# Down-projection tail: early operand sums for the fifth product, deeper weight lead, moved residual reloads, and a pinned, staggered final normalisation

A Trainium2 kernel in Tile, reviewed for correctness before it was run.

## The reference

~~~python
import math
import jax, jax.numpy as jnp
from jax import lax
import numpy as np
D_MODEL = 1024
BATCH = 1
SEQ = 1024
DEPTH = 1
N_DIFF_HEADS = 4
DIFF_HEAD_DIM = 64
DIFF_WIDTH = N_DIFF_HEADS * 2 * DIFF_HEAD_DIM
N_MLA_HEADS = 4
MLA_NOPE_DIM = 128
MLA_ROPE_DIM = 64
MLA_QK_DIM = MLA_NOPE_DIM + MLA_ROPE_DIM
MLA_V_DIM = 128
MLA_Q_RANK = 384
MLA_KV_RANK = 256
MLA_WIDTH = N_MLA_HEADS * MLA_V_DIM
MIX_WIDTH = DIFF_WIDTH + MLA_WIDTH
IN_WIDTH = 3 * DIFF_WIDTH + MLA_Q_RANK + MLA_KV_RANK + MLA_ROPE_DIM
IN_SPLITS = [DIFF_WIDTH, 2 * DIFF_WIDTH, 3 * DIFF_WIDTH,
             3 * DIFF_WIDTH + MLA_Q_RANK, 3 * DIFF_WIDTH + MLA_Q_RANK + MLA_KV_RANK]
D_FF = -(-8 * D_MODEL // (3 * 256)) * 256
N_MOD = 6
Q_BLOCK = 128
ROPE_THETA = 10000.0
EPS = 1e-6
kernel_name = "hybrid_diffattn_mla_adaln_block"
def rms_norm(x, g):
    xf = x.astype(jnp.float32)
    y = xf * lax.rsqrt(jnp.mean(xf * xf, axis=-1, keepdims=True) + EPS)
    return (y * g.astype(jnp.float32)).astype(x.dtype)
def apply_rope(x, cos, sin):
    half = x.shape[-1] // 2
    x1, x2 = x[..., :half], x[..., half:]
    return jnp.concatenate([x1 * cos - x2 * sin, x1 * sin + x2 * cos], axis=-1)
def _scores(q, k, start, end, scale):
    s = jnp.einsum('bqhd,bkhd->bhqk', q[:, start:end], k[:, :end],
                   preferred_element_type=jnp.float32)
    return s * scale
def diff_attention(q1, q2, k1, k2, v, lam, slopes):
    S = q1.shape[1]
    scale = DIFF_HEAD_DIM ** -0.5
    outs = []
    for start in range(0, S, Q_BLOCK):
        end = start + Q_BLOCK
        rel = jnp.arange(start, end)[:, None] - jnp.arange(end)[None, :]
        causal = rel >= 0
        alibi = -slopes[:, None, None] * rel.astype(jnp.float32)[None]
        s1 = jnp.where(causal, _scores(q1, k1, start, end, scale) + alibi, -jnp.inf)
        s2 = jnp.where(causal, _scores(q2, k2, start, end, scale) + alibi, -jnp.inf)
        p = jax.nn.softmax(s1, axis=-1) - lam * jax.nn.softmax(s2, axis=-1)
        outs.append(jnp.einsum('bhqk,bkhd->bqhd', p.astype(v.dtype), v[:, :end]))
    return jnp.concatenate(outs, axis=1)
def causal_attention(q, k, v, scale):
    S = q.shape[1]
    outs = []
    for start in range(0, S, Q_BLOCK):
        end = start + Q_BLOCK
        causal = (jnp.arange(start, end)[:, None] - jnp.arange(end)[None, :]) >= 0
        s = jnp.where(causal, _scores(q, k, start, end, scale), -jnp.inf)
        p = jax.nn.softmax(s, axis=-1)
        outs.append(jnp.einsum('bhqk,bkhd->bqhd', p.astype(v.dtype), v[:, :end]))
    return jnp.concatenate(outs, axis=1)
def hybrid_mixer(h, w_in, lq1, lk1, lq2, lk2, g_diff_out, g_q_lat, w_q_up,
                 g_kv_lat, w_kv_up, w_out, cos, sin, lambda_init):
    B, S, _ = h.shape
    proj = h @ w_in
    dq, dk, dv, q_lat, kv_lat, k_rope = jnp.split(proj, IN_SPLITS, axis=-1)
    dq = dq.reshape(B, S, N_DIFF_HEADS, 2, DIFF_HEAD_DIM)
    dk = dk.reshape(B, S, N_DIFF_HEADS, 2, DIFF_HEAD_DIM)
    dv = dv.reshape(B, S, N_DIFF_HEADS, 2 * DIFF_HEAD_DIM)
    lam = (jnp.exp(jnp.sum(lq1.astype(jnp.float32) * lk1.astype(jnp.float32)))
           - jnp.exp(jnp.sum(lq2.astype(jnp.float32) * lk2.astype(jnp.float32)))
           + lambda_init)
    slopes = 2.0 ** (-8.0 * jnp.arange(1, N_DIFF_HEADS + 1, dtype=jnp.float32) / N_DIFF_HEADS)
    o_diff = diff_attention(dq[..., 0, :], dq[..., 1, :], dk[..., 0, :], dk[..., 1, :],
                            dv, lam, slopes)
    o_diff = rms_norm(o_diff, g_diff_out) * (1.0 - lambda_init)
    q = (rms_norm(q_lat, g_q_lat) @ w_q_up).reshape(B, S, N_MLA_HEADS, MLA_QK_DIM)
    q_nope, q_pe = q[..., :MLA_NOPE_DIM], q[..., MLA_NOPE_DIM:]
    q_pe = apply_rope(q_pe, cos[:, None, :], sin[:, None, :])
    kv = (rms_norm(kv_lat, g_kv_lat) @ w_kv_up).reshape(B, S, N_MLA_HEADS, MLA_NOPE_DIM + MLA_V_DIM)
    k_nope, v = kv[..., :MLA_NOPE_DIM], kv[..., MLA_NOPE_DIM:]
    k_pe = apply_rope(k_rope, cos, sin)
    k_pe = jnp.broadcast_to(k_pe[:, :, None, :], (B, S, N_MLA_HEADS, MLA_ROPE_DIM))
    q_full = jnp.concatenate([q_nope, q_pe], axis=-1)
    k_full = jnp.concatenate([k_nope, k_pe], axis=-1)
    o_mla = causal_attention(q_full, k_full, v, MLA_QK_DIM ** -0.5)
    merged = jnp.concatenate([o_diff.reshape(B, S, DIFF_WIDTH),
                              o_mla.reshape(B, S, MLA_WIDTH)], axis=-1)
    return merged @ w_out
def swiglu(h, w_gate, w_up, w_down):
    return (jax.nn.silu(h @ w_gate) * (h @ w_up)) @ w_down
def setup_inputs(seed: int = 0) -> dict:
    key = jax.random.key(seed)
    ks = jax.random.split(key, 24)
    f32 = jnp.float32
    def w(k, fan_in, fan_out, mult=1.0):
        return jax.random.normal(k, (DEPTH, fan_in, fan_out), f32) * (fan_in ** -0.5) * mult
    def gain(k, n):
        return 1.0 + 0.1 * jax.random.normal(k, (DEPTH, n), f32)
    gate_offset = jnp.repeat(jnp.array([0.0, 0.0, 1.0, 0.0, 0.0, 1.0], f32), D_MODEL)
    return {
        "x": jax.random.normal(ks[0], (BATCH, SEQ, D_MODEL), f32),
        "c": jax.random.normal(ks[1], (BATCH, D_MODEL), f32),
        "w_ada": w(ks[2], D_MODEL, N_MOD * D_MODEL, 0.1),
        "b_ada": 0.02 * jax.random.normal(ks[3], (DEPTH, N_MOD * D_MODEL), f32) + gate_offset[None],
        "g_mix": gain(ks[4], D_MODEL),
        "w_in": w(ks[5], D_MODEL, IN_WIDTH),
        "lambda_q1": 0.1 * jax.random.normal(ks[6], (DEPTH, DIFF_HEAD_DIM), f32),
        "lambda_k1": 0.1 * jax.random.normal(ks[7], (DEPTH, DIFF_HEAD_DIM), f32),
        "lambda_q2": 0.1 * jax.random.normal(ks[8], (DEPTH, DIFF_HEAD_DIM), f32),
        "lambda_k2": 0.1 * jax.random.normal(ks[9], (DEPTH, DIFF_HEAD_DIM), f32),
        "g_diff_out": gain(ks[10], 2 * DIFF_HEAD_DIM),
        "g_q_lat": gain(ks[11], MLA_Q_RANK),
        "w_q_up": w(ks[12], MLA_Q_RANK, N_MLA_HEADS * MLA_QK_DIM),
        "g_kv_lat": gain(ks[13], MLA_KV_RANK),
        "w_kv_up": w(ks[14], MLA_KV_RANK, N_MLA_HEADS * (MLA_NOPE_DIM + MLA_V_DIM)),
        "w_out": w(ks[15], MIX_WIDTH, D_MODEL),
        "g_ffn": gain(ks[16], D_MODEL),
        "w_ffn_gate": w(ks[17], D_MODEL, D_FF),
        "w_ffn_up": w(ks[18], D_MODEL, D_FF),
        "w_ffn_down": w(ks[19], D_FF, D_MODEL),
        "g_final": 1.0 + 0.1 * jax.random.normal(ks[20], (D_MODEL,), f32),
    }
def reference(x, c, w_ada, b_ada, g_mix, w_in, lambda_q1, lambda_k1, lambda_q2, lambda_k2,
              g_diff_out, g_q_lat, w_q_up, g_kv_lat, w_kv_up, w_out, g_ffn,
              w_ffn_gate, w_ffn_up, w_ffn_down, g_final):
    S = x.shape[1]
    inv_freq = ROPE_THETA ** (-jnp.arange(0, MLA_ROPE_DIM, 2, dtype=jnp.float32) / MLA_ROPE_DIM)
    ang = jnp.arange(S, dtype=jnp.float32)[:, None] * inv_freq[None, :]
    cos = jnp.cos(ang).astype(x.dtype)
    sin = jnp.sin(ang).astype(x.dtype)
    c_act = jax.nn.silu(c)
    for l in range(DEPTH):
        lambda_init = 0.8 - 0.6 * math.exp(-0.3 * l)
        mod = c_act @ w_ada[l] + b_ada[l]
        sh_a, sc_a, g_a, sh_f, sc_f, g_f = jnp.split(mod[:, None, :], N_MOD, axis=-1)
        h = rms_norm(x, g_mix[l]) * (1.0 + sc_a) + sh_a
        x = x + g_a * hybrid_mixer(h, w_in[l], lambda_q1[l], lambda_k1[l], lambda_q2[l],
                                   lambda_k2[l], g_diff_out[l], g_q_lat[l], w_q_up[l],
                                   g_kv_lat[l], w_kv_up[l], w_out[l], cos, sin, lambda_init)
        h = rms_norm(x, g_ffn[l]) * (1.0 + sc_f) + sh_f
        x = x + g_f * swiglu(h, w_ffn_gate[l], w_ffn_up[l], w_ffn_down[l])
    return rms_norm(x, g_final)
_drawn_inputs = setup_inputs
def setup_inputs(seed=0):
    import zlib
    import numpy as np
    out = dict(_drawn_inputs(seed))
    spreads = {}
    factors = {'lambda_q1': 200.0,
     'lambda_k2': 200.0,
     'g_q_lat': 6.939,
     'g_kv_lat': 4.117,
     'lambda_k1': 8.0}
    for name, (base, spread) in spreads.items():
        noise = np.random.default_rng([zlib.crc32(name.encode()), seed]).standard_normal(out[name].shape)
        drawn = base * np.exp(spread * noise) if base else spread * noise
        out[name] = __import__('jax').numpy.asarray(drawn.astype(out[name].dtype))
    for name, factor in factors.items():
        out[name] = (out[name] * factor).astype(out[name].dtype)
    return out
~~~

## The kernel before

This version passed the check below.

Parts that the change does not touch are left out, as marked.

~~~python
from contextlib import ExitStack
import numpy as np
import concourse.bass as bass
import concourse.tile as tile
from concourse import mybir
F32 = mybir.dt.float32
F32R = mybir.dt.float32r
AF = mybir.ActivationFunctionType
ALU = mybir.AluOpType
P = 128
S = 1024
D = 1024
KT = 8
NF = 22
EPS = 1e-6
SLOPES = [0.25, 0.0625, 0.015625, 0.00390625]
MLA_SCALE = 192 ** -0.5
NBUF = 49
LT = 4
PD = 1
DSP = 2
ALLOW = [(0, 'rope'), (12, ('qup', 2)), (25, None)]
SPILL = 'gpsimd'
DS = 4
ND = 2
LA = 5
PUMP = (1, 1)
LC = 1
KEEP = [(n, (0, b)) for n in ("qn", "kn", "qp") for b in range(2)]
LEAD = 2
COMB = lambda h, i: i < 5 or i%2
ND0 = 3
WOE = [('vector', 'gpsimd', None), ('vector', 'gpsimd', None), ('vector', 'gpsimd', None), ('vector', 'gpsimd', None), ('gpsimd', 'vector', None), ('gpsimd', 'vector', None), ('gpsimd', 'vector', None), ('gpsimd', 'vector', None)]
WOL = {-9: 0, -8: 1, -7: 2, -3: 3, 2: 5, 4: 7}
WOD = {1: [0], 3: [1], 5: [2]}
AL = {6: 0, 7: 2}
FILL0 = (1, 1, 1, 1)
LEAD2 = 4
GSP = 'gpsimd'
AHEAD = 4
DN = 4
LV = 2
NFILL = 20
GQ = 18
GK = 3
LA0 = 2
QRE = 'gpsimd'
ORD0 = [(1, 1), (0, 1), (0, 2), (1, 2), (0, 2), (0, 0), (0, 0), (0, 0), (1, 0), (1, 0), (1, 0), (1, 0)]
IT0 = (0, 4, 1, 2, 3, 5, 6, 7)
NLATE = 1
DLEAD = 3
class Stream:
    def __init__(self, ahead):
        self.items = []
        self.index = {}
        self.d = 0
        self.p = 0
        self.ahead = ahead
        self.end = 0
    def allow(self, name=None):
        self.end = len(self.items) if name is None else self.index[name] + 1
    def add(self, name, dma, prep):
        self.index[name] = len(self.items)
        self.items.append((dma, prep))
    def load(self, n=1):
        for _ in range(n):
            if self.d < len(self.items):
                self.items[self.d][0]()
                self.d += 1
    def pump(self, n=1):
        for _ in range(n):
            if self.p >= self.end:
                return
            while self.d <= self.p:
                self.load()
            self.items[self.p][1]()
            self.p += 1
            while self.d < min(self.p + self.ahead, self.end):
                self.load()
    def need(self, name):
        self.end = max(self.end, self.index[name] + 1)
        while self.p <= self.index[name]:
            self.pump()
def emit(ctx, tc, a, out, dbg=None, rec=None):
    nc = rec or tc.nc
    con = ctx.enter_context(tc.tile_pool(name="con", bufs=1))
    sp = ctx.enter_context(tc.tile_pool(name="sp", bufs=1))
    sm = ctx.enter_context(tc.tile_pool(name="sm", bufs=1))
    pp = ctx.enter_context(tc.tile_pool(name="pp", bufs=1, space=bass.MemoryType.PSUM))
    dr = ctx.enter_context(tc.tile_pool(name="dr", bufs=1, space=bass.MemoryType.DRAM))
# ... lines 91 to 94 left out
    def slot(shape, dt, name):
# ... lines 96 to 98 left out
        return sp.tile([P] + list(shape), dt, name=n, tag="s", bufs=NBUF)
    def psd():
        return pp.tile([P, 2, 512], F32, name=nm("psd"), tag="d", bufs=ND)
    def psb():
        return pp.tile([P, 512], F32, name=nm("psb"), tag="b", bufs=8 - 2 * ND)
    def small(w, name, bufs=6):
        return sm.tile([P, w], F32, name=nm(name), tag=name, bufs=bufs)
    def f(ap):
        return ap.bitcast(F32)
    ld = nc.sync.dma_start
    mm = nc.tensor.matmul
    pin = tc.keep_in_program_order
    sd = getattr(nc, SPILL).dma_start
    deferred = []
    def defer(n, fn):
        deferred.append([n, fn])
    def tick():
        for e in deferred:
# ... lines 117 to 125 left out
    def pn(ins):
        if pinned[0]:
            pin(ins)
    def sub(eng, o, x, y):
        pn(eng.tensor_tensor(out=o, in0=x, in1=y, op=ALU.subtract))
    def split(raw, hi, lo, eng=None, heng=None):
        if heng is None:
            pn(nc.scalar.copy(hi, raw))
        else:
            pn(heng.tensor_copy(hi, raw))
        sub(eng or nc.vector, lo, raw, f(hi))
    vecs = slot([1024], F32, "vecs")
    ld(out=vecs[:78, 0:128], in_=a["vecs"])
    ident = con.tile([P, P], F32, name="ident")
    nc.scalar.dma_start(out=ident, in_=a["ident"])
    ones = con.tile([P, P], F32, name="ones")
    nc.vector.memset(ones, 1.0)
    mhalf = con.tile([P, 8], F32, name="mhalf")
    nc.vector.memset(mhalf, -0.5)
    warm = con.tile([P, 1], F32, name="warm")
    nc.scalar.activation(warm, ones[:, 0:1], AF.Silu)
    V = con.tile([P, 78], F32, name="V")
    V1 = con.tile([P, 48], F32, name="V1")
    cact = con.tile([P, 8], F32, name="cact")
    acol = con.tile([P, 2, 8], F32, name="acol")
    fcol = con.tile([P, 2, 8], F32, name="fcol")
    g08 = con.tile([P, 1], F32, name="g08")
    rsd = con.tile([P, 4, 8], F32, name="rsd")
    rs1 = con.tile([P, 4, 8], F32, name="rs1")
    neglam = con.tile([P, 1], F32, name="neglam")
    ssall = con.tile([P, 8, 2], F32, name="ssall")
    xr = {}
    def load_x(t):
        xr[t] = slot([1024], F32, "x")
        pn(ld(out=xr[t], in_=a["x"][t * P:(t + 1) * P, :]))
    wz = slot([1024], F32R, "wz")
    pn(nc.vector.tensor_copy(wz[:, 0:512], ones[:, 0:1].to_broadcast([P, 512])))
# ... lines 163 to 176 left out
    def b1col(sec, j):
        return V1[:, 8 * sec + j:8 * sec + j + 1]
    def rstd_of(ss, n, w=1, out_=None):
        r = out_ if out_ is not None else small(w, "rstd")
        pn(nc.gpsimd.tensor_scalar(out=r, in0=ss, scalar1=1.0 / n, scalar2=EPS, op0=ALU.mult, op1=ALU.add))
        pn(nc.gpsimd.tensor_tensor(out=r, in0=r, in1=mhalf[:, 0:w], op=ALU.pow))
        return r
    W = {}
    CHUNKS = {0: 1, 1: 1, 2: 2, 4: 2, 6: 2}
    adar = {}
    adac = {}
    def load_ada(k, q):
# ... lines 189 to 191 left out
        adar[k, q] = slot([per, 256 * n], F32, "ada")
        pn(ld(out=adar[k, q], in_=src[:, q * per:(q + 1) * per, :]))
    def ada_kt(k, kt):
        n = CHUNKS[k]
        per = 4 // n
        return adar[k, kt // per][:, kt % per, :]
    def ada_sum(k, kts, sb=False):
# ... lines 199 to 201 left out
        e = adac[k]
        if not sb and e[0] is None:
            e[0] = psb()
        for kt in kts:
# ... lines 206 to 218 left out
    def ada_cols(k):
        n = CHUNKS[k]
        ps, acc, _ = adac.pop(k)
        for s in range(2 * n):
            pn(mm(ps[:, s:s + 1], lhsT=acc[:, s * 128:(s + 1) * 128], rhs=ones[:, 0:1], start=True, stop=True))
        sc = ps[:, 0:2 * n].rearrange("p (k s) -> p s k", s=2)
        return lambda: acol_of(k, n, sc[:, 0, :], sc[:, 1, :])
    raws = {}
    def witem(st, name, src, shape, eng=None, split_=None, view=None):
        def dma():
            raws[name] = slot(shape, F32, "raw")
            ld(out=raws[name], in_=src)
        def prep():
            hi = slot(shape, F32R, "whi")
            lo = slot(shape, F32R, "wlo")
            split(raws[name], hi, lo, eng)
            W[name] = (hi, lo)
            del raws[name]
        st.add(name, dma, prep)
    st = Stream(5)
    win = a["w_in"]
    raww = {}
    def load_w(k):
        raww[k] = slot([1024], F32, "raw")
        pn(ld(out=raww[k], in_=win[k * P:(k + 1) * P, 0:1024]))
    def whi(k, eng=None):
        W["s0", k] = (slot([1024], F32R, "whi"), slot([1024], F32R, "wlo"))
# ... lines 246 to 249 left out
    def wlo(k):
        hi, lo = W["s0", k]
        sub(nc.gpsimd, lo, raww.pop(k), f(hi))
    for t in range(4):
        load_x(t)
# ... lines 255 to 268 left out
    def ada_items(sec, done):
        its = []
        for kt in range(8):
            def dma(kt=kt):
                raws[("ad", sec, kt)] = slot([1024], F32, "adr")
                ld(out=raws[("ad", sec, kt)], in_=a["w_ada"][kt * P:(kt + 1) * P, sec * 1024:(sec + 1) * 1024])
            def prep(kt=kt):
                src = raws.pop(("ad", sec, kt))
# ... lines 277 to 365 left out
    def scratch(name, shape):
        scr[name] = dr.tile(shape, F32, name="scr_" + name)
# ... lines 368 to 373 left out
    scratch("qp", [2, 2, P, 2, 512])
    def evac(ps, scale, hi, lo):
        if scale == 1.0:
            nc.scalar.copy(hi, ps)
# ... lines 378 to 381 left out
    def evac_qk(ps, m, hf):
        E = slot([2, 512], F32R, "E")
# ... lines 384 to 456 left out
    def g1_0(k, z):
        if z == 0 and k < 7:
            h_T(0, k + 1)
        if z == 1 and k == 0:
            ada_sum(2, range(2))
            ada_cols(1)()
# ... lines 463 to 465 left out
            for j in (2, 3):
                whi(j)
                wlo(j)
        if z == 1 and k in (1, 3, 5):
            n = k + 3
            if n < 8:
# ... lines 472 to 476 left out
            if n < 8:
                ada_sum(n, range(3, 6))
        if z == 1 and k in (2, 4, 6):
            h_split(0, k + 1)
            n = k + 2
            if n < 8:
                ada_sum(n, range(6, 8))
                for j in (n, n + 1):
                    whi(j)
                    wlo(j)
        if k == 6 and z == 1:
            st.ahead = 5
            st.allow(("ad", 2, 3))
# ... lines 490 to 523 left out
    KB = {}
    lat = {}
    def lat_q(t):
        d = psb()
        for k in range(8):
            A = [z[:, (t % 4) * 128:(t % 4 + 1) * 128] for z in h_op(t // 4, k)]
            mm3(d[:, 0:384], A, [z[:, k % 2, :] for z in W["lq", k // 2]], k == 0, k == 7)
        n = slot([384], F32, "latq")
        ss = small(1, "ssq")
        nc.scalar.activation(n, d[:, 0:384], AF.Square, accum_out=ss)
        nc.scalar.activation(n, d[:, 0:384], AF.Copy, scale=rstd_of(ss, 384))
        lat["q", t] = n
    def lat_k(t):
        d = psb()
        for k in range(8):
            A = [z[:, (t % 4) * 128:(t % 4 + 1) * 128] for z in h_op(t // 4, k)]
            mm3(d[:, 0:320], A, [z[:, k % 3, :] for z in W["lk", k // 3]], k == 0, k == 7)
        n = slot([640], F32, "latk")
        ss = small(1, "ssk")
        nc.scalar.activation(n[:, 0:256], d[:, 0:256], AF.Square, accum_out=ss)
        rk = rstd_of(ss, 256)
        cs = raws["rope"][:, t, 0, :]
        sn = raws["rope"][:, t, 1, :]
        x = n[:, 512:576]
        nc.scalar.copy(x, d[:, 256:320])
# ... lines 549 to 556 left out
    def lat_T(kind, hf):
        dst, n, col = (ql, 3, 72) if kind == "q" else (kvl, 2, 75)
        pair = None
        for c in range(3):
# ... lines 561 to 570 left out
            if c < n:
                gcol = V[:, col + c:col + c + 1]
                nc.scalar.activation(hi, ps, AF.Copy, scale=gcol)
                nc.vector.scalar_tensor_tensor(out=lo, in0=ps, scalar=gcol, in1=f(hi), op0=ALU.mult, op1=ALU.subtract)
                dst[hf, c] = (hi, lo)
            else:
# ... lines 577 to 579 left out
    def evac_E(ps, scale, name, idx):
        E = slot([2, 512], F32R, "E")
        evac(ps, scale, E[:, 0, :], E[:, 1, :])
        if (name, idx) in KEEP:
            op[(name,) + idx] = E
# ... lines 585 to 597 left out
    def up_qpe(hf):
        for tt in range(4):
# ... lines 600 to 602 left out
            for k in range(3):
                A = [z[:, tt * 128:(tt + 1) * 128] for z in ql[hf, k]]
                B = [z.rearrange("p (h c) -> p h c", c=192)[:, :, 128:192] for z in W["qup", k]]
# ... lines 606 to 608 left out
            x = o.rearrange("p (h c) -> p h c", c=64)
            cs = raws["rope"][:, t, 0, :].unsqueeze(1).to_broadcast([P, 4, 64])
            sn = raws["rope"][:, t, 1, :]
            t1, t2 = n[:, 0, 0], n[:, 0, 1]
            nc.vector.tensor_tensor(out=t1, in0=x, in1=cs, op=ALU.mult)
# ... lines 614 to 621 left out
    def up_qpe_T(hf):
        for hp in range(2):
            E = slot([2, 512], F32R, "qp")
            for b in range(2):
                d = psb()
                for tt in range(4):
                    nc.tensor.transpose(d[:, tt * 128:(tt + 1) * 128],
                                        qr[hf, tt][:, hp * 2 + b].rearrange("p u c -> p (u c)"), ident)
                nc.scalar.activation(E[:, b, :], d, AF.Copy, scale=-1.0)
                nc.vector.scalar_tensor_tensor(out=E[64:128, b, :], in0=d[64:128], scalar=-1.0, in1=f(E[64:128, b, :]),
                                               op0=ALU.mult, op1=ALU.subtract)
            if ("qp", (hp, hf)) in KEEP:
                op["qp", hp, hf] = E
# ... lines 635 to 637 left out
    def up_v(hf, tt):
        d = psb()
        for k in range(2):
            A = [z[:, tt * 128:(tt + 1) * 128] for z in kvl[hf, k]]
            B = [z.rearrange("p (h c) -> p h c", c=256)[:, :, 128:256] for z in W["kvup", k]]
# ... lines 643 to 645 left out
    tabs = con.tile([P, 2, 1024], F32, name="tabs")
    pin(ld(out=tabs, in_=a["tabs"]))
    lam = slot([256], F32, "lam")
    ld(out=lam, in_=a["lam"].to_broadcast([P, 256]))
    lsum = small(2, "lsum")
    lj = slot([64], F32, "lj")
    for u in range(2):
        nc.vector.tensor_tensor_reduce(out=lj, in0=lam[:, u * 128:u * 128 + 64], in1=lam[:, u * 128 + 64:u * 128 + 128],
                                       op0=ALU.mult, op1=ALU.add, scale=1.0, scalar=0.0, accum_out=lsum[:, u:u + 1])
    nc.scalar.activation(lsum, lsum, AF.Exp)
    nc.vector.tensor_tensor(out=neglam, in0=lsum[:, 0:1], in1=lsum[:, 1:2], op=ALU.subtract)
    nc.vector.tensor_scalar(out=neglam, in0=neglam, scalar1=-1.0, scalar2=-0.2, op0=ALU.mult, op1=ALU.add)
    st2 = Stream(2)
    def row_item(key, src, sec, eng=nc.gpsimd, leng=None, heng=None):
        def dma():
            raws[key] = slot([1024], F32, "raw")
            ld(out=raws[key], in_=src)
        def prep():
            r = raws.pop(key)
            hi = slot([1024], F32R, "dhi")
            lo = slot([1024], F32R, "dlo")
            eng.tensor_tensor(out=r, in0=r, in1=gbc[sec], op=ALU.mult)
            split(r, hi, lo, leng, heng)
            W[key] = (hi, lo)
        st2.add(key, dma, prep)
    scratch("g", [NF, P, 1024])
    LO, HI = slice(0, 512), slice(512, 1024)
    stt = {}
    def dn_item(i, c):
        key = ("dn", i, c)
        ga = scr["g"][2 * c:2 * c + 2]
        wa = a["w_down"][2 * c * P:(2 * c + 2) * P, :].rearrange("(f p) n -> f p n", p=P)
        g0, g1, w0, w1 = ga[0], ga[1], wa[0], wa[1]
        def dma():
            r = slot([2, 512], F32, "raw")
            q = None
            if i in "57":
                q = slot([2, 512], F32, "raw")
                if i == "5":
                    ld(out=r, in_=ga[:, :, HI].rearrange("f p t -> p f t"))
                    ld(out=q, in_=w0.rearrange("p (f n) -> p f n", f=2))
                else:
                    ld(out=r, in_=g0.rearrange("p (f n) -> p f n", f=2))
                    ld(out=q, in_=wa[:, :, HI].rearrange("f p t -> p f t"))
            else:
                x, y = {"1": (g0[:, LO], w0[:, LO]), "2": (g1[:, LO], w1[:, LO]), "6": (g0[:, LO], w1[:, HI]),
                        "3": (g1[:, LO], w1[:, HI]), "4": (g1[:, HI], w1[:, LO])}[i]
                ld(out=r[:, 0, :], in_=x)
                ld(out=r[:, 1, :], in_=y)
            raws[key] = (r, q)
        def prep():
            r, q = raws.pop(key)
            v = nc.vector
            if i == "5":
                z = stt[c] = slot([2, 512], F32, "stt")
                v.tensor_tensor(out=z[:, 0, :], in0=r[:, 0, :], in1=r[:, 1, :], op=ALU.add)
                sub(v, z[:, 1, :], q[:, 1, :], q[:, 0, :])
                r = z
            elif i == "6":
                z = stt[c]
                sub(v, z[:, 0, :], z[:, 0, :], r[:, 0, :])
                sub(v, z[:, 1, :], r[:, 1, :], z[:, 1, :])
                r = z
            elif i == "7":
                sub(v, r[:, 0, :], r[:, 0, :], r[:, 1, :])
                sub(v, r[:, 1, :], q[:, 1, :], q[:, 0, :])
            elif i == "3":
                sub(v, r[:, 0, :], r[:, 0, :], stt[c][:, 0, :])
            elif i == "4":
                sub(v, r[:, 1, :], stt.pop(c)[:, 1, :], r[:, 1, :])
            hi = slot([2, 512], F32R, "dhi")
            lo = slot([2, 512], F32R, "dlo")
            split(r, hi, lo)
            W[key] = (hi, lo)
        st2.add(key, dma, prep)
    for k in range(8):
        row_item(("wo", k), a["w_out"][k * P:(k + 1) * P, :], 2, *(e and getattr(nc, e) for e in WOE[k]))
    def ops_items(kind, c):
        key = (kind, c)
        def raw(u):
            def dma():
                raws[key, u] = slot([8, 128], F32, "raw")
                ld(out=raws[key, u], in_=a["w_" + kind][2 * c + u])
            return dma
        def pair(name, src):
# ... lines 731 to 736 left out
        def first():
            pair("12", raws[key, 0])
        def sums():
            r1, r2 = raws[key, 0], raws[key, 1]
            s = slot([8, 128], F32, "ssum")
            t = slot([8, 128], F32, "ssum")
            add = nc.gpsimd.tensor_tensor
            add(out=s[:, 0:4, :], in0=r2[:, 0:4, :], in1=r2[:, 4:8, :], op=ALU.add)
            sub(nc.gpsimd, s[:, 4:8, :], s[:, 0:4, :], r1[:, 0:4, :])
            pair("56", s)
            sub(nc.gpsimd, t[:, 0:4, :], r1[:, 0:4, :], r2[:, 0:4, :])
            sub(nc.gpsimd, t[:, 4:8, :], r1[:, 4:8, :], s[:, 4:8, :])
            raws[key, 2] = t
        def third():
            pair("73", raws.pop((key, 2)))
        def fourth():
            raws.pop((key, 0))
            r = raws.pop((key, 1))
            w = slot([8, 128], F32R, "w4")
            split(r[:, 4:8, :], w[:, 0:4, :], w[:, 4:8, :])
            W["4", c, kind] = (w[:, 0:4, :], w[:, 4:8, :])
        none = lambda: None
        return [(("A",) + key, raw(0), first), (("S",) + key, raw(1), sums), (("T",) + key, none, third),
                (("D",) + key, none, fourth)]
    NP = NF // 2
    KINDS = ("gate", "up")
    late_ada = row_bc(5)
    for c in range(NP):
        its = [it for kind in KINDS for it in ops_items(kind, c)]
        for z in IT0 if c == 0 else range(8):
            st2.add(*its[z])
        if c >= 1:
            for _ in range(2):
                if late_ada:
                    st2.add(*late_ada.pop(0))
    ORDER = "1256734"
    for i in ORDER:
        for c in range(NP):
            dn_item(i, c)
    def load_t(key, src):
        t = slot([2, 512], F32R, "op")
        if key[0] in ("A", "Q", "K"):
            for u in range(2):
                l = {"A": 0, "Q": 1, "K": u}[key[0]]
                ld(out=f(t[u * 64:(u + 1) * 64]), in_=src[l].rearrange("(m r) t -> r m t", m=2))
        else:
            ld(out=f(t), in_=src)
        op[key] = t
    def loads_of(kind, h, hf):
        r = []
        if kind == "D":
            r.append(lambda: load_t(("A", h, hf), scr["q"][h, hf]))
            for b in range(hf + 1):
                r.append(lambda b=b: load_t(("K", h, b), scr["k"][h, b]))
            r.insert(1, lambda: load_t(("Q", h, hf), scr["q"][h, hf]))
            for b in range(hf + 1):
                r.append(lambda b=b: load_t(("DV", h, b), scr["dv"][h, b].rearrange("p l t d -> p l (t d)")))
        else:
            if h % 2 == 0 and ("qp", (h // 2, hf)) not in KEEP:
                r.append(lambda: load_t(("qp", h // 2, hf), scr["qp"][h // 2, hf]))
            for n in ("qn", "kn"):
                if (n, (h, hf)) not in KEEP:
                    r.append(lambda n=n: load_t((n, h, hf), scr[n][h, hf]))
            r.append(lambda: load_t(("MV", h, hf), scr["mv"][h, hf].rearrange("p l t d -> p l (t d)")))
        return r
    MG = {}
    su = {}
    PT = {}
    def softmax_in(n, src, L, tab, scale, st_, m):
        s, nb, rs = st_["s"][m], st_["nb"], st_["rs"]
        nc.vector.tensor_tensor_reduce(out=s, in0=src, in1=tab, op0=ALU.add, op1=ALU.min, scale=scale, scalar=3.0e38,
                                       accum_out=nb[:, m:m + 1])
        nc.scalar.activation(s, s, AF.Exp, bias=nb[:, m:m + 1], scale=-1.0, accum_out=rs[:, m:m + 1])
    def score_parts(n, unit):
        kind, h, i = unit
        L = 128 * (i + 1)
        hq, qo = i // 4, (i % 4) * 128
        w = 2 if kind == "D" else 1
        e = {"L": L, "nb": small(w, "nb"), "rs": small(w, "rs"), "rr": small(w, "rr")}
        su[n] = e
        if kind == "D":
# ... lines 818 to 850 left out
    def mid(n, unit):
        e = su[n]
        kind, h, i = unit
        nc.vector.reciprocal(e["rr"], e["rs"])
        if kind == "D":
            nc.vector.tensor_scalar(out=e["nb"][:, 0:1], in0=e["rs"][:, 0:1], scalar1=e["rr"][:, 1:2], scalar2=neglam,
                                    op0=ALU.mult, op1=ALU.mult)
            nc.gpsimd.tensor_copy(rs1[:, h, i:i + 1], e["rr"][:, 0:1])
# ... lines 859 to 871 left out
    def t_parts(n, unit):
# ... lines 873 to 875 left out
        for g in range(i // 4 + 1):
            def part(g=g):
# ... lines 878 to 882 left out
                key = (kind, h, i // 2, g)
                if key not in PT:
                    if min(4, 2 * (i // 2) + 2 - 4 * g) == 2:
                        t = slot([2, 2, 256], F32R, "pt")
# ... lines 887 to 891 left out
                nc.scalar.copy(hi, src)
                sub(nc.vector, lo, src, f(hi))
            r.append(part)
        return r
    def pv(kind, h, j):
# ... lines 897 to 914 left out
        o = o_[:, 0:256]
        sq = slot([256], F32, "sq")
        nc.scalar.activation(hi, o, AF.Copy, scale=g08)
        nc.vector.scalar_tensor_tensor(out=lo, in0=o, scalar=g08, in1=f(hi), op0=ALU.mult, op1=ALU.subtract)
        nc.scalar.activation(sq, o, AF.Square)
        def norm():
            o = psb()
            for u in range(2):
                mm(o[:, 256 + u:257 + u], lhsT=sq[:, u * 128:(u + 1) * 128], rhs=ones[:, 0:1], start=True, stop=True)
            r = rsd[:, h, 2 * j:2 * j + 2]
            r1 = rs1[:, h, 2 * j:2 * j + 2]
# ... lines 926 to 953 left out
    for z, u in enumerate(ms):
        while len(ds) > 0 and (nds - len(ds)) * DSP <= z:
            units.append(ds.pop(0))
        units.append(u)
    units += ds
    NU = len(units)
    NS = NU + LT + 2
# ... lines 961 to 967 left out
    def step(n, LA):
        k = 0
        while loads and (loads[0][0] <= n or (k < 2 and loads[0][0] <= n + LA)):
            loads.pop(0)[1]()
            k += 1
        sc = score_parts(n, units[n]) if n < NU else []
        tp = t_parts(n - LT, units[n - LT]) if LT <= n < NU + LT else []
        for z in range(2):
            if z < len(tp):
                tp[z]()
            if z == 0 and 1 <= n < NU + 1:
                mid(n - 1, units[n - 1])
            if z < len(sc):
# ... lines 981 to 983 left out
        if LT + 1 <= n < NU + LT + 1:
            kind, h, i = units[n - LT - 1]
            if i % 2 == 1:
                pv(kind, h, i // 2)
            su.pop(n - LT - 1)
        tick()
    x1 = {}
    xn = {}
    h2 = {}
    def heads(o, hds, n, t):
        hf, c0 = t // 4, (t % 4) * 128
        for z, hd in enumerate(hds):
            L_ = [MG[hd, hf][:, l, c0:c0 + 128] for l in range(2)]
# ... lines 997 to 1007 left out
    for t in range(8):
        d = psb()
        for k in range(8):
            A = [z[:, (t % 4) * 128:(t % 4 + 1) * 128] for z in h_op(t // 4, k)]
# ... lines 1012 to 1044 left out
    n0 = done
    for z, (cost, fn) in enumerate(fill):
        fn()
        for q, name in ALLOW:
            if z == q:
# ... lines 1050 to 1071 left out
    def wout_m(t):
        r = x1[t]
        d = psd()
        for n in range(2):
            heads(d[:, n, :], range(4, 8), n, t)
        nc.vector.tensor_tensor(out=r, in0=d.rearrange("p a b -> p (a b)"), in1=r, op=ALU.add)
    scratch("x1", [8, P, 1024])
    def norm2(t):
        n = xn[t] = slot([1024], F32, "xn")
        ss = small(1, "ss")
        nc.scalar.activation(n, x1[t], AF.Square, accum_out=ss)
        nc.vector.tensor_scalar(out=n, in0=x1[t], scalar1=rstd_of(ss, D), scalar2=None, op0=ALU.mult)
        sd(out=scr["x1"][t], in_=x1.pop(t))
    A = {}
    sa = {}
    def act(h, z, jp):
        s = sa[h, z, jp] = slot([2, 512], F32, "ht")
        for j in range(2):
            k = 4 * z + 2 * jp + j
            ps = psb()
            for t in range(4):
                nc.tensor.transpose(ps[:, t * 128:(t + 1) * 128], xn[h * 4 + t][:, k * 128:(k + 1) * 128], ident)
            nc.scalar.activation(s[:, j, :], ps, AF.Identity, scale=fcol[:, 0, k:k + 1], bias=fcol[:, 1, k:k + 1])
    def aop(n, jp, src):
        hi, lo = A[n, jp] = (slot([2, 512], F32R, "ah"), slot([2, 512], F32R, "al"))
# ... lines 1097 to 1100 left out
    def act_ps(z, jp):
        d = psd()
        for j in range(2):
            k = 4 * z + 2 * jp + j
            for t in range(4):
                nc.tensor.transpose(d[:, j, t * 128:(t + 1) * 128], xn[4 + t][:, k * 128:(k + 1) * 128], ident)
            nc.scalar.activation(d[:, j, :], d[:, j, :], AF.Identity, scale=fcol[:, 0, k:k + 1], bias=fcol[:, 1, k:k + 1])
        return d
    def half1(jp):
# ... lines 1110 to 1113 left out
        sa["7", jp] = a12
        sub(nc.vector, a11, a12, a11)
        sub(nc.vector, t2, a22, a11)
        aop("6", jp, t2)
        if jp:
            aop("5", jp, a11)
        sub(nc.vector, a12, a22, a12)
        aop("3", jp, a22)
        sub(nc.gpsimd, a21, a21, t2)
        if not jp:
            aop("5", jp, a11)
        sa["4", jp] = a21
    def rest(n, jp):
        aop(n, jp, sa[n, jp])
    def ahead(name, lead=LEAD):
        z = min(st2.index[name] + lead, len(st2.items) - 1)
        st2.ahead = AHEAD
        st2.end = max(st2.end, min(z + 1 + AHEAD, len(st2.items)))
# ... lines 1132 to 1134 left out
    def more(n):
        for _ in range(n):
            if fill:
                fill.pop(0)()
    for t in range(8):
        if t >= ND0:
# ... lines 1141 to 1150 left out
    for k in range(8):
        W.pop(("wo", k))
    fill = [lambda: half1(0), lambda: half1(1)] + [lambda n=n, jp=jp: rest(n, jp) for n in "74" for jp in range(2)]
    def product(n, c, kind):
        o = psb()
        w, x = W[n, c, kind], A[n, 0] + A[n, 1]
        for l, r in ((0, 0), (1, 0), (0, 1)):
            for k in range(4):
                mm(o, lhsT=w[l][:, k, :], rhs=x[2 * (k // 2) + r][:, k % 2, :], start=(l + r == 0 and k == 0), stop=(r == 1 and k == 3))
        del W[n, c, kind]
        return o
    def gu(c, kind, res):
# ... lines 1163 to 1165 left out
        C = [slot([2, 512], F32, "cf") for _ in range(2)]
# ... lines 1167 to 1206 left out
    A.clear()
    gbc["fin"] = slot([1024], F32, "gfin")
    ld(out=gbc["fin"], in_=a["g_final"].to_broadcast([P, 1024]))
    gf, gfin = gbc[5], gbc["fin"]
    uw = [slot([2, 512], F32, "uw") for _ in range(4)]
    u = [uw[t // 2][:, t % 2, :] for t in range(4)]
    w = [uw[2 + t // 2][:, t % 2, :] for t in range(4)]
    ssq = {}
    osl = {}
    pend = []
    vtt = nc.vector.tensor_tensor
    def load_x1(t):
        x1[t] = slot([1024], F32, "x1")
        ld(out=x1[t], in_=scr["x1"][t])
    def gated(o, t, half):
        r = x1[t][:, half]
        vtt(out=o, in0=o, in1=gf[:, half], op=ALU.mult)
        vtt(out=r, in0=o, in1=r, op=ALU.add)
    def sq(t, half, n):
        if t not in osl:
            osl[t] = slot([1024], F32, "o")
            ssq[t] = ssall[:, t, :]
        nc.scalar.activation(osl[t][:, half], x1[t][:, half], AF.Square, accum_out=ssq[t][:, n:n + 1])
    def evac_dn(i, o, t):
        if i == "1":
            nc.scalar.copy(u[t], o)
        elif i == "2":
            vtt(out=o, in0=o, in1=u[t], op=ALU.add)
            gated(o, t, LO)
        elif i == "5":
            nc.scalar.copy(w[t], o)
        elif i == "6":
            vtt(out=u[t], in0=o, in1=u[t], op=ALU.add)
            vtt(out=w[t], in0=w[t], in1=u[t], op=ALU.add)
        elif i == "7":
            vtt(out=u[t], in0=o, in1=u[t], op=ALU.add)
            vtt(out=o, in0=o, in1=w[t], op=ALU.add)
            gated(o, 4 + t, HI)
            sq(4 + t, HI, 1)
        elif i == "3":
            vtt(out=o, in0=o, in1=w[t], op=ALU.add)
            gated(o, t, HI)
            sq(t, slice(0, 1024), 0)
            rs = rstd_of(ssq[t][:, 0:1], D)
            def scale():
                nc.vector.scalar_tensor_tensor(out=osl[t], in0=x1[t], scalar=rs, in1=gfin, op0=ALU.mult, op1=ALU.mult)
                ld(out=out[t * P:(t + 1) * P, :], in_=osl.pop(t))
                x1.pop(t)
            pend.append(scale)
    def base21(t):
        r = x1[4 + t][:, LO]
        vtt(out=u[t], in0=u[t], in1=gf[:, LO], op=ALU.mult)
        vtt(out=r, in0=u[t], in1=r, op=ALU.add)
        rh = x1[4 + t][:, HI]
        nc.gpsimd.tensor_tensor(out=rh, in0=rh, in1=gfin[:, HI], op=ALU.mult)
    def last21(o, t):
        t4 = 4 + t
        r = x1[t4]
        vtt(out=o, in0=o, in1=gf[:, LO], op=ALU.mult)
        sub(nc.vector, r[:, LO], r[:, LO], o)
        sq(t4, LO, 0)
        ss = ssq[t4]
        vtt(out=ss[:, 0:1], in0=ss[:, 0:1], in1=ss[:, 1:2], op=ALU.add)
        rs = rstd_of(ss[:, 0:1], D)
        nc.scalar.activation(osl[t4][:, HI], r[:, HI], AF.Copy, scale=rs)
        nc.vector.scalar_tensor_tensor(out=osl[t4][:, LO], in0=r[:, LO], scalar=rs, in1=gfin[:, LO], op0=ALU.mult, op1=ALU.mult)
        for half in (HI, LO):
            ld(out=out[t4 * P:(t4 + 1) * P, half], in_=osl[t4][:, half])
    for n, i in enumerate(ORDER):
        if n % 2:
            e = [psd() for _ in range(2)]
            o = [e[t // 2][:, t % 2, :] for t in range(4)]
        else:
            o = [psb() for _ in range(4)]
        TL = 7 if i == "4" else NP
        seq = [(c, t) for c in range(TL) for t in range(4)] + [(c, t) for t in range(4) for c in range(TL, NP)]
        for c, t in seq:
            if t == 0:
                ahead(("dn", i, c), DLEAD)
                if i in "17" and c in (2, 4, 6, 8):
                    load_x1((c - 2) // 2 + (0 if i == "1" else 4))
            hi, lo = W["dn", i, c]
            tt = slice(t * 128, (t + 1) * 128)
            mm(o[t], lhsT=hi[:, 0, tt], rhs=hi[:, 1, :], start=c == 0, stop=False)
            mm(o[t], lhsT=hi[:, 0, tt], rhs=lo[:, 1, :], start=False, stop=False)
            mm(o[t], lhsT=lo[:, 0, tt], rhs=hi[:, 1, :], start=False, stop=c == NP - 1)
            if t == 3:
                del W["dn", i, c]
                for _ in range(2 if i == "4" else 1):
                    if pend:
                        pend.pop(0)()
            if i == "4" and c == NP - 1:
                last21(o[t], t)
        if i != "4":
            pend += [lambda i=i, z=z, t=t: evac_dn(i, z, t) for t, z in enumerate(o)]
        if i == "3":
            pend += [lambda t=t: base21(t) for t in range(4)]
    assert not pend
_INS = ["x", "vecs", "ident", "ada_a", "ada_b", "w_ada", "b_ada", "w_in", "rope", "w_q_up", "w_kv_up", "tabs", "lam", "w_out",
        "w_gate", "w_up", "w_down", "g_final"]
def layout(inputs):
    g = {n: np.asarray(v) for n, v in inputs.items()}
    r = {}
    r["x"] = g["x"][0]
    r["vecs"] = np.concatenate([g["c"][0].reshape(8, 128), g["b_ada"][0].reshape(48, 128), g["g_mix"][0].reshape(8, 128),
                                g["g_ffn"][0].reshape(8, 128), g["g_q_lat"][0].reshape(3, 128),
                                g["g_kv_lat"][0].reshape(2, 128), g["g_diff_out"][0].reshape(1, 128)])
    r["ident"] = np.eye(128, dtype=np.float32)
    wa = g["w_ada"][0]
    sec = wa.reshape(8, 128, 6, 8, 128)
    cols = np.stack([sec[:, :, 1], sec[:, :, 0]], 3).transpose(2, 1, 0, 3, 4).reshape(8, 128, 8, 256)
    r["ada_a"] = cols[:2]
    r["ada_b"] = cols[2:].reshape(3, 2, 128, 8, 256).transpose(0, 2, 3, 1, 4).reshape(3, 128, 8, 512)
    r["w_ada"] = wa
    r["b_ada"] = g["b_ada"]
    r["w_in"] = g["w_in"][0]
    inv = np.float32(10000.0) ** (-np.arange(0, 64, 2, dtype=np.float32) / np.float32(64))
    ang = np.arange(S, dtype=np.float32)[:, None] * inv[None]
    cos, sin = np.cos(ang), np.sin(ang)
    tab = np.stack([np.concatenate([cos, cos], 1), np.concatenate([-sin, sin], 1)], 1).astype(np.float32)
    r["rope"] = tab.reshape(8, 128, 2, 64).transpose(1, 0, 2, 3)
    r["w_q_up"] = g["w_q_up"][0]
    r["w_kv_up"] = g["w_kv_up"][0]
    rel = np.arange(P)[:, None] + 896 - np.arange(S)[None, :]
    r["tabs"] = np.stack([np.where(rel >= 0, rel, 1.0e30), np.where(rel >= 0, 0.0, 1.0e30)], 1).astype(np.float32)
# ... lines 1332 to 1338 left out
def kernel(**inputs):
# ... lines 1340 to 1343 left out
    for n, v in layout(inputs).items():
        arrays[f"in_{n}_dram"] = v
        a[n] = nc.dram_tensor(f"in_{n}_dram", v.shape, mybir.dt.from_np(v.dtype), kind="ExternalInput").ap()
    out = nc.dram_tensor("out_0_dram", (S, D), F32, kind="ExternalOutput").ap()
# ... lines 1348 to 1352 left out
~~~

## The change

The seven-product down projection should spend less time waiting for operands. The sums that product 5 needs are moved into separate "s" stream items: six are placed among the items of products 1 and 2, and the rest come just before their use, so product 5 only has to split a finished sum. The operand lead grows from 3 to 5, and the residual rows are reloaded in phases 2 and 6. In the last phase each row tile's remaining normalisation is held back by one tile and pinned, so the next tile's PSUM work goes ahead of the wait for the row statistic.

~~~diff
--- before.py
+++ after.py
@@ -47,9 +47,10 @@
 QRE = 'gpsimd'
 ORD0 = [(1, 1), (0, 1), (0, 2), (1, 2), (0, 2), (0, 0), (0, 0), (0, 0), (1, 0), (1, 0), (1, 0), (1, 0)]
 IT0 = (0, 4, 1, 2, 3, 5, 6, 7)
 NLATE = 1
-DLEAD = 3
+DLEAD = 5
+EARLY = [("1", 4), ("1", 7), ("1", 10), ("2", 2), ("2", 5), ("2", 8)]
 class Stream:
     def __init__(self, ahead):
         self.items = []
         self.index = {}
@@ -676,13 +677,15 @@
         ga = scr["g"][2 * c:2 * c + 2]
         wa = a["w_down"][2 * c * P:(2 * c + 2) * P, :].rearrange("(f p) n -> f p n", p=P)
         g0, g1, w0, w1 = ga[0], ga[1], wa[0], wa[1]
         def dma():
+            if i == "5":
+                return
             r = slot([2, 512], F32, "raw")
             q = None
-            if i in "57":
+            if i in "s7":
                 q = slot([2, 512], F32, "raw")
-                if i == "5":
+                if i == "s":
                     ld(out=r, in_=ga[:, :, HI].rearrange("f p t -> p f t"))
                     ld(out=q, in_=w0.rearrange("p (f n) -> p f n", f=2))
                 else:
                     ld(out=r, in_=g0.rearrange("p (f n) -> p f n", f=2))
@@ -693,15 +696,17 @@
                 ld(out=r[:, 0, :], in_=x)
                 ld(out=r[:, 1, :], in_=y)
             raws[key] = (r, q)
         def prep():
-            r, q = raws.pop(key)
+            r, q = raws.pop(key, (None, None))
             v = nc.vector
-            if i == "5":
+            if i == "s":
                 z = stt[c] = slot([2, 512], F32, "stt")
                 v.tensor_tensor(out=z[:, 0, :], in0=r[:, 0, :], in1=r[:, 1, :], op=ALU.add)
                 sub(v, z[:, 1, :], q[:, 1, :], q[:, 0, :])
-                r = z
+                return
+            elif i == "5":
+                r = stt[c]
             elif i == "6":
                 z = stt[c]
                 sub(v, z[:, 0, :], z[:, 0, :], r[:, 0, :])
                 sub(v, z[:, 1, :], r[:, 1, :], z[:, 1, :])
@@ -771,9 +776,13 @@
                     st2.add(*late_ada.pop(0))
     ORDER = "1256734"
     for i in ORDER:
         for c in range(NP):
+            if i == "5" and c >= 6:
+                dn_item("s", c)
             dn_item(i, c)
+            if (i, c) in EARLY:
+                dn_item("s", EARLY.index((i, c)))
     def load_t(key, src):
         t = slot([2, 512], F32R, "op")
         if key[0] in ("A", "Q", "K"):
             for u in range(2):
@@ -1260,19 +1269,23 @@
         rh = x1[4 + t][:, HI]
         nc.gpsimd.tensor_tensor(out=rh, in0=rh, in1=gfin[:, HI], op=ALU.mult)
     def last21(o, t):
         t4 = 4 + t
-        r = x1[t4]
-        vtt(out=o, in0=o, in1=gf[:, LO], op=ALU.mult)
-        sub(nc.vector, r[:, LO], r[:, LO], o)
-        sq(t4, LO, 0)
-        ss = ssq[t4]
-        vtt(out=ss[:, 0:1], in0=ss[:, 0:1], in1=ss[:, 1:2], op=ALU.add)
-        rs = rstd_of(ss[:, 0:1], D)
-        nc.scalar.activation(osl[t4][:, HI], r[:, HI], AF.Copy, scale=rs)
-        nc.vector.scalar_tensor_tensor(out=osl[t4][:, LO], in0=r[:, LO], scalar=rs, in1=gfin[:, LO], op0=ALU.mult, op1=ALU.mult)
-        for half in (HI, LO):
-            ld(out=out[t4 * P:(t4 + 1) * P, half], in_=osl[t4][:, half])
+        r, ss = x1[t4], ssq[t4]
+        pin(vtt(out=o, in0=o, in1=gf[:, LO], op=ALU.mult))
+        pin(vtt(out=r[:, LO], in0=r[:, LO], in1=o, op=ALU.subtract))
+        pin(nc.scalar.activation(osl[t4][:, LO], r[:, LO], AF.Square, accum_out=ss[:, 0:1]))
+        for fn in tail:
+            fn()
+        def rest():
+            pin(vtt(out=ss[:, 0:1], in0=ss[:, 0:1], in1=ss[:, 1:2], op=ALU.add))
+            rs = rstd_of(ss[:, 0:1], D)
+            pin(nc.scalar.activation(osl[t4][:, HI], r[:, HI], AF.Copy, scale=rs))
+            pin(nc.vector.scalar_tensor_tensor(out=osl[t4][:, LO], in0=r[:, LO], scalar=rs, in1=gfin[:, LO], op0=ALU.mult, op1=ALU.mult))
+            for half in (HI, LO):
+                ld(out=out[t4 * P:(t4 + 1) * P, half], in_=osl[t4][:, half])
+        tail[:] = [rest]
+    tail = []
     for n, i in enumerate(ORDER):
         if n % 2:
             e = [psd() for _ in range(2)]
             o = [e[t // 2][:, t % 2, :] for t in range(4)]
@@ -1282,10 +1295,10 @@
         seq = [(c, t) for c in range(TL) for t in range(4)] + [(c, t) for t in range(4) for c in range(TL, NP)]
         for c, t in seq:
             if t == 0:
                 ahead(("dn", i, c), DLEAD)
-                if i in "17" and c in (2, 4, 6, 8):
-                    load_x1((c - 2) // 2 + (0 if i == "1" else 4))
+                if i in "26" and c in (2, 4, 6, 8):
+                    load_x1((c - 2) // 2 + (0 if i == "2" else 4))
             hi, lo = W["dn", i, c]
             tt = slice(t * 128, (t + 1) * 128)
             mm(o[t], lhsT=hi[:, 0, tt], rhs=hi[:, 1, :], start=c == 0, stop=False)
             mm(o[t], lhsT=hi[:, 0, tt], rhs=lo[:, 1, :], start=False, stop=False)
@@ -1300,9 +1313,10 @@
         if i != "4":
             pend += [lambda i=i, z=z, t=t: evac_dn(i, z, t) for t, z in enumerate(o)]
         if i == "3":
             pend += [lambda t=t: base21(t) for t in range(4)]
-    assert not pend
+    for fn in tail:
+        fn()
 _INS = ["x", "vecs", "ident", "ada_a", "ada_b", "w_ada", "b_ada", "w_in", "rope", "w_q_up", "w_kv_up", "tabs", "lam", "w_out",
         "w_gate", "w_up", "w_down", "g_final"]
 def layout(inputs):
     g = {n: np.asarray(v) for n, v in inputs.items()}
~~~

## The check

The check is the build for the chip, then a run in the instruction-level simulator with its race detector on. The run must end, and the outputs must be finite and agree with the reference within bounds. The ways it can end:

A. it passes
B. a data race: two accesses to the same memory (SBUF, PSUM or DRAM) that nothing orders, a PSUM bank conflict among them
C. a semaphore race: a wait that different increments can meet, or an increment or clear that is not ordered with a wait and can change what the wait sees
D. deadlock or hang: instructions wait on each other for ever, whether the build finds the cycle, the simulator stops, or the run times out
E. NaN or inf turns up in an output or on the way
F. wrong values: finite, but they differ from the reference by more than the check allows
G. a read of memory that was never written or still holds another tile's data, or an access out of bounds
H. the build refuses the kernel: no space, an operand or instruction that the hardware rules do not allow, or a check of the builder such as low-precision accumulation
I. the chip stops the program with an error

## The review, before the run

**Slots of tag "s" (49), the main risk.** A larger lead, sums that live longer and earlier reloads all cost slots. In program order `ahead(("dn", i, c), DLEAD)` leaves at most 6 prepared items of 2 slots each (12). With `AHEAD = 4` it also leaves raws for 4 items.
- End of phase 6 and start of phase 7: gf and gfin 2, `uw` 4, `x1` 8, `stt` 11, which is 25. Add W 12 and four "7" items of two raws (8), for 45.
- Phase 3 after the evacuations of product 7: 25 plus 4 `osl` is 29. Add W 12 and raws 4, for 45.
- Phase 4: when its first trip starts, the prep of "4" has already popped `stt` 0 to 5, so 5 remain. Then 2 + 4 + 8 + 5 + 8 `osl` + 12 + 4 gives 43.
- Phase 5: "5" items hold no raws and "s" items hold two, so the total is about 35.
- End of gate/up: "s",0 sits behind ("1",4). With a lead of 2 it is first loaded just before product 4 of the last `up` chunk. It takes two raws, after 24 of the 28 `A` tiles have had their last use.

Each allocation can be met by releases that come earlier in the code, so no slot cycle appears. This count deserves the least trust, because parts of `gu` and of `ahead` are not shown.

**Coverage and order of "s".** `EARLY` has six entries, giving chunks 0 to 5. `if i == "5" and c >= 6` gives 6 to 10. All eleven `stt[c]` are made before the matching "5" in stream order. The "s" prep returns before `hi`/`lo`, so it leaves no unused W entry. The "5" `dma` returns early, and its prep takes `raws.pop(key, (None, None))` and then `r = stt[c]`. Product 6 changes `stt[c]` in place only after the split of "5" has read it, and Tile orders that write after the read. Products 3 and 4 read it as before.

**Membership tests.** `i in "s7"` and `i in "26"` are safe for one-character names. The dictionary of operands is never indexed with "s" or "5".

**DRAM reads.** "s",c reads `scr["g"][2c:2c+2]`. During gate/up the reach is at most six items past the last one, up to ("s",0); the g rows of these items were written several chunks earlier. Later reads come after all gate/up code.

**Residual rows.** `x1[0..3]` load in phase 2 and are first used by the evacuation of "2", which is emitted in phase 5. `x1[4..7]` load in phase 6 and are first used by the evacuation of "7" in phase 3. Both are in time.

**Pending list without the assert.** Phase 4 begins with 4 evacuations and 4 `base21`, and gains 4 `scale` calls, 12 in all. Trips c = 0 to 6 pop two each, which is 14. All 12 finish before the first `last21`, including the gfin multiply of `rh`.

**`last21` and `tail`.** Each call emits multiply, subtract and Square, then runs the previous tile's `rest`, then stores its own. `rest` 0 to 2 run at t = 1 to 3, and the final loop runs `rest` 3, so all eight half-row stores are emitted. `tail[:] =` mutates the shared list, and `rest` captures that call's `t4`, `r` and `ss`. The inner name hides the outer `rest(n, jp)` only inside `last21`. `osl[t4]` and column 1 of `ss` come from `sq(4 + t, HI, 1)`.

**Pins.** All pinned instructions follow program order, which agrees with their data dependences, so the extra ordering closes no cycle. Same-engine read-after-write between pinned instructions already occurs in `rstd_of`.

**Small tiles and PSUM.** Four `rstd` tiles from product 3 end by c = 5, and about two are live afterwards, out of 6. The alternation of `psb` (4) and `psd` (2) is unchanged. Each VectorE instruction has one PSUM input, which respects the limit on the Trainium skill's page "PSUM — Partial Sum Buffer".

**Numerics.** The same operations run on the same operands, and only their placement moves.

Chances: A 88%, B 2%, C 1%, D 4%, E 1%, F 1%, G 1%, H 2%, I 0%.

Forecast: A

## The result

The version passed the check. It also gave the right result on a Trainium2 chip.

## An earlier try

An earlier version of this change produced NaN or inf:

~~~text
output 0 (1, 1024, 1024): relative error nan (under 2e-2 is asked for); farthest at (0, 896, 0): nan for -0.06332989037036896; 131072 of 1048576 elements are not finite
~~~

From that version to this one:

~~~diff
--- before.py
+++ after.py
@@ -1308,19 +1308,20 @@
                 for _ in range(2 if i == "4" else 1):
                     if pend:
                         pend.pop(0)()
             if i == "4" and c == NP - 1:
                 last21(o[t], t)
         if i != "4":
             pend += [lambda i=i, z=z, t=t: evac_dn(i, z, t) for t, z in enumerate(o)]
         if i == "3":
             pend += [lambda t=t: base21(t) for t in range(4)]
-    assert not pend
+    for fn in tail:
+        fn()
 _INS = ["x", "vecs", "ident", "ada_a", "ada_b", "w_ada", "b_ada", "w_in", "rope", "w_q_up", "w_kv_up", "tabs", "lam", "w_out",
         "w_gate", "w_up", "w_down", "g_final"]
 def layout(inputs):
     g = {n: np.asarray(v) for n, v in inputs.items()}
     r = {}
     r["x"] = g["x"][0]
     r["vecs"] = np.concatenate([g["c"][0].reshape(8, 128), g["b_ada"][0].reshape(48, 128), g["g_mix"][0].reshape(8, 128),
                                 g["g_ffn"][0].reshape(8, 128), g["g_q_lat"][0].reshape(3, 128),
                                 g["g_kv_lat"][0].reshape(2, 128), g["g_diff_out"][0].reshape(1, 128)])
~~~

## Why

**The staggered tail is the place an earlier try decides.** `last21` no longer finishes its own tile. It runs what the previous call left (`for fn in tail: fn()`), then stores its own closure with `tail[:] = [rest]`. Calls at t = 0 to 3 therefore emit the `rest` of t = 0, 1 and 2. The fourth needs the new loop after the phases.

The earlier try differs only there: it had `assert not pend` and no closing loop. Its report is "131072 of 1048576 elements are not finite", at (0, 896, 0). That is 128 × 1024 elements starting at row 7 × 128, the tile t4 = 4 + 3. Its two half-row stores were never emitted, and the simulator fills unwritten memory with NaN. No printed line reads those rows back, and the fault appeared in the output comparison.

**The pending list.** Removing the assert is harmless. Phase 4 begins with four evacuations of "3" and four `base21`, and the evacuations append four `scale` calls. Two pops per trip over c = 0 to 5 use up all twelve, before the first `last21`. The earlier try reached its comparison with the assert still in place, which agrees.

**Early sums.** `EARLY` gives chunks 0 to 5, and `if i == "5" and c >= 6` gives 6 to 10, each ahead of its "5" item. The "5" prep takes `r = stt[c]` and splits it; "6" then changes the same tile in place. Tile orders that write after both reads of the split, because the stream puts "5" first. Swapping these items would have split the wrong sums (not run). A gap in the chunk numbers would have stopped the Python code with a missing key (not run).

**DRAM rows of g.** "s",0 reads rows 0 and 1 and stands behind ("1",4), whose `g0` is row 8. Likewise "s",1 needs rows up to 3 behind row 14, and "s",2 rows up to 5 behind row 20. An early sum thus asks for no later row than an item already ahead of it. This assumes that gate/up writes the rows in chunk order, in code left out above; the pass agrees.

**Residual rows.** `x1[0..3]` load in phase 2, and the evacuations of "2" that use them are popped in phase 5. `x1[4..7]` load in phase 6 and are used from phase 3 on. Loading the first four at the same trips of phase 5 would be too late, since the first evacuation is popped at c = 0 (not run).

**Pins.** On VectorE the order is multiply and subtract of tile t, then the add and final multiply of tile t − 1. On ScalarE it is Square of t, then Copy of t − 1. Square of t reads what the subtract of t wrote, which stands earlier, and `rest` of t − 1 reads results of its own tile and `gfin`, all emitted earlier. The build found no cycle.

**Not settled.** The passing build shows that the 49 slots of tag "s" suffice, but not the true peak or how much more lead would fit. No run with the pins left out, or with another `EARLY`, is shown. Nothing above gives a time.

## On a chip

A simulator pass does not by itself show that every wait holds under real timing: the Trainium skill's "VectorE: DVE Perf Modes" reports stale data when a Vector instruction reads what the one before it wrote without a wait. The multiply and subtract in `last21` are such a write and read, so they depend on the wait that Tile generates. Here the chip run gave the right result too. What the missing rows of the earlier try would have held on a chip rests on nothing shown.

## The review in hindsight

The forecast was right. The step that decided it is "`rest` 0 to 2 run at t = 1 to 3, and the final loop runs `rest` 3, so all eight half-row stores are emitted." That count is exactly what the earlier try fails, and the review made it from the code without knowing of that try. Its count of twelve pending calls against fourteen pops also closed the question that the removed assert raised.

Two steps are thinner than they look. The argument for the DRAM reads used an estimated reach into code that is left out. The order within the stream gives a firmer reason: each early sum stands behind an item of product 1 that reads a later row of g. The remark that read-after-write between pinned instructions "already occurs in `rstd_of`" depends on `pn`, which pins only `if pinned[0]`, and no printed line shows where that flag is set. Neither affects the conclusion. The slot counts, given the least trust, were borne out only as far as a passing build goes.

## What to carry to other kernels

When work is delayed by one trip, count the delayed parts against the trips and look for the code that runs the last one after the loop. A count of non-finite elements and the index reported with it can point to the missing trip: here 131072 elements and row 896 fit exactly one row tile of 128 × 1024. An assert on one queue, as on `pend`, says nothing about a second queue added beside it.
